# A change to a kernel

A Trainium2 kernel in raw Bass. Each change is traced through the code before it is run; then its result is given, and at the end why.

## The inputs

From the reference program:

~~~python
D_MODEL = 1024
BATCH = 1
SEQ = 512
DEPTH = 2
N_BRANCHES = 4
BRANCH_WIDTH = D_MODEL // 4
HEAD_DIM = 64
N_HEADS = BRANCH_WIDTH // HEAD_DIM
HGRN_CHUNK = 64
IDX_HEADS = 8
IDX_DIM = 32
TOPK_MAX = 256
Q_BLOCK = 128
ROPE_THETA = 10000.0
RWKV_W_LORA = 32
RWKV_A_LORA = 32
RWKV_V_LORA = 32
RWKV_G_LORA = 64
RWKV_COLS = 3 * BRANCH_WIDTH + RWKV_W_LORA + RWKV_A_LORA + RWKV_G_LORA
D_FF = 4 * D_MODEL
NORM_EPS = 1e-6
RWKV_GN_EPS = 64e-5
MASK_VALUE = -1e30
COL_SIZES = (
    BRANCH_WIDTH, BRANCH_WIDTH, BRANCH_WIDTH, BRANCH_WIDTH,
    BRANCH_WIDTH, BRANCH_WIDTH, BRANCH_WIDTH,
    IDX_HEADS * IDX_DIM, IDX_DIM, IDX_HEADS,
    RWKV_COLS,
    BRANCH_WIDTH, BRANCH_WIDTH, BRANCH_WIDTH, N_HEADS,
    N_BRANCHES * D_MODEL,
)
IN_COLS = sum(COL_SIZES)
kernel_name = 'hybrid_gated_hgrn2_dsa_rwkv7_fox'
F32 = jnp.float32
_drawn_inputs = setup_inputs
def setup_inputs(seed: int = 0) -> dict:
    key = jax.random.key(seed)
    ks = jax.random.split(key, 32)
    W = BRANCH_WIDTH
    def nrm(k, shape, scale):
        return scale * jax.random.normal(k, shape, F32)
    def gain(k, n):
        return 1.0 + nrm(k, (DEPTH, n), 0.02)
    return {
        'x': nrm(ks[0], (BATCH, SEQ, D_MODEL), 1.0),
        'norm_mix_pre': gain(ks[1], D_MODEL),
        'norm_mix_post': gain(ks[2], D_MODEL),
        'norm_mlp_pre': gain(ks[3], D_MODEL),
        'norm_mlp_post': gain(ks[4], D_MODEL),
        'w_in': nrm(ks[5], (DEPTH, D_MODEL, IN_COLS), D_MODEL ** -0.5),
        'w_branch': nrm(ks[6], (DEPTH, N_BRANCHES, W, D_MODEL), W ** -0.5),
        'w_out': nrm(ks[7], (DEPTH, D_MODEL, D_MODEL), D_MODEL ** -0.5),
        'hgrn_lb_logits': nrm(ks[8], (DEPTH, W), 1.0),
        'hgrn_norm_w': gain(ks[9], HEAD_DIM),
        'fox_f_bias': 2.0 + nrm(ks[10], (DEPTH, N_HEADS), 0.5),
        'rwkv_mu': jax.random.uniform(ks[11], (DEPTH, RWKV_COLS), F32),
        'rwkv_w0': -3.0 + nrm(ks[12], (DEPTH, W), 1.0),
        'rwkv_w2': nrm(ks[13], (DEPTH, RWKV_W_LORA, W), 0.5 * RWKV_W_LORA ** -0.5),
        'rwkv_a0': nrm(ks[14], (DEPTH, W), 0.5),
        'rwkv_a2': nrm(ks[15], (DEPTH, RWKV_A_LORA, W), RWKV_A_LORA ** -0.5),
        'rwkv_g2': nrm(ks[16], (DEPTH, RWKV_G_LORA, W), RWKV_G_LORA ** -0.5),
        'rwkv_k_k': 0.85 + nrm(ks[17], (DEPTH, W), 0.05),
        'rwkv_k_a': 1.0 + nrm(ks[18], (DEPTH, W), 0.05),
        'rwkv_r_k': nrm(ks[19], (DEPTH, N_HEADS, HEAD_DIM), 0.1),
        'rwkv_ln_w': gain(ks[20], W),
        'rwkv_ln_b': nrm(ks[21], (DEPTH, W), 0.02),
        'rwkv_v0': nrm(ks[22], (DEPTH - 1, W), 0.5),
        'rwkv_v1': nrm(ks[23], (DEPTH - 1, W, RWKV_V_LORA), W ** -0.5),
        'rwkv_v2': nrm(ks[24], (DEPTH - 1, RWKV_V_LORA, W), RWKV_V_LORA ** -0.5),
        'w_up': nrm(ks[25], (DEPTH, D_MODEL, D_FF), D_MODEL ** -0.5),
        'w_down': nrm(ks[26], (DEPTH, D_FF, D_MODEL), D_FF ** -0.5),
    }
def setup_inputs(seed=0):
    import zlib
    import numpy as np
    out = dict(_drawn_inputs(seed))
    spreads = {}
    factors = {'norm_mlp_pre': 2.72,
     'norm_mlp_post': 2.907,
     'hgrn_norm_w': 13.517,
     'rwkv_ln_w': 19.107,
     'rwkv_ln_b': 18.539,
     'norm_mix_post': 2.749,
     'fox_f_bias': 5.521,
     'rwkv_r_k': 4.058}
    for name, (base, spread) in spreads.items():
        noise = np.random.default_rng([zlib.crc32(name.encode()), seed]).standard_normal(out[name].shape)
        drawn = base * np.exp(spread * noise) if base else spread * noise
        out[name] = jnp.asarray(drawn.astype(out[name].dtype))
    for name, factor in factors.items():
        out[name] = (out[name] * factor).astype(out[name].dtype)
    return out
~~~

## The kernel

This version passes the check below. Parts that the changes do not touch are left out, as marked.

~~~python
import numpy as np
import concourse.bass as bass
from concourse import mybir
from contextlib import ExitStack
LAYERS, T, D = 2, 512, 1024
P = 128
KT = D // P
W = D // 4
HD = 64
H = W // HD
NT = T // P
FT = W // P
IH, IDIM, TOPK = 8, 32, min(256, T // 4)
# ... lines 14 to 40 left out
DENSE = [(name, i) + UNIT[name] for name, i0, i1 in ORDER for i in range(i0, i1)]
MLP0 = len(DENSE)
BANK0 = -MLP0 % 4
INDEX = {(n, i): k for k, (n, i, _, _) in enumerate(DENSE)}
# ... lines 45 to 70 left out
SLOT = [slot_of(c) for c in range(CHUNKS)]
# ... lines 72 to 77 left out
END, _n = [], 0
# ... lines 79 to 81 left out
def schedule():
    reach, taken, gated = {}, {}, {}
    at = 0
    def place(key, steps, limit):
        nonlocal at
        at = max(at, min(at + steps, END[INDEX[limit]]))
# ... lines 88 to 91 left out
        at = max(at, end)
# ... lines 93 to 95 left out
    for lv in range(8):
# ... lines 97 to 123 left out
        for lv in range(1, 7):
            for n in range(2):
                place(("c_level", c, lv, n), FILL["c_level"][n], ("gate2", 2))
        for i in range(3):
            place(("c_out", c, i), FILL["c_out"][i], ("gate2", 2))
# ... lines 129 to 137 stand in the diff
            place(("d_att", i, n), FILL["d_att"][n], ("gate3", 3))
            taken[("d_att", i, n)] = held
    all_of("branches", ("branch3", KT - 1))
    all_of("rest", ("out", KT - 1))
    return reach, taken, gated
# ... lines 143 to 149 stand in the diff
                ("foxb", 1), ("mu", 7), ("w0", 2), ("a0", 2), ("kk", 2), ("ka", 2), ("rk", 2), ("lnw", 2),
                ("lnb", 2), ("v0", 2), ("flag", 1)):
    PC[name] = _n
    _n += n
NPAR = _n
PAR = NPAR + 256 + 64 + 256
CC, _n = {}, 0
for name, n in (("ones", P), ("eps", 1), ("ident", P), ("blk", P), ("roth", P), ("roti", P), ("rep", P), ("reprot", P),
                ("cneg", P), ("slt", P), ("sle", P), ("sgt", P), ("sel", H), ("seg", T)):
    CC[name] = _n
    _n += n
NCON = _n
NHEAD = P + 1
LEVELS = [2 ** i for i in range(7)]
# ... lines 164 to 201 left out
        self.handle, self.name, self.per_layer, self.count = handle, name, per_layer, 0
    def at(self, layer, k):
        return self.handle, layer * self.per_layer + k
    def up(self, times=1):
        self.count += times
        return self.handle, 1
def trunk_kernel(nc, x_in, wproj, wmerge, wrest, par_in, con_in, mask_in, rope_in, out):
# ... lines 209 to 211 left out
    MUL, ADD, SUB = ALU.mult, ALU.add, ALU.subtract
    ctx = ExitStack()
    with ctx:
# ... lines 215 to 220 stand in the diff
        x = sb("x", [P, KT, T])
# ... lines 222 to 234 left out
        slab = sb("slab", [P, 20, FT * T])
# ... lines 236 to 244 left out
        con = sb("con", [P, NCON])
# ... lines 246 to 248 left out
        par = sb("par", [P, PAR])
# ... lines 250 to 254 left out
        lb = sb("lb", [P, 2, FT])
        col = sb("col", [P, 8, 8])
        rstd_t = sb("rstd_t", [P, NT])
        npre = sb("next_pre", [P, KT])
        v1st = sb("v1st", [P, FT, T])
        ps = [ctx.enter_context(nc.psum_tensor(f"bank{i}", [P, 512], f32)) for i in range(8)]
        def S(i, half=None):
            v = slab[:, i, :].rearrange("p (t n) -> p t n", t=FT)
            return v if half is None else v[:, half, :]
        def C(name, lo=0, hi=P, n=P):
            return con[lo:hi, CC[name]:CC[name] + n]
        def pcol(name, i=0, lo=0, hi=P):
            return par[lo:hi, PC[name] + i:PC[name] + i + 1]
        def gain_col(name, m):
            return npre[:, m:m + 1] if name == "npre" else pcol(name, m)
        def heads(ap):
            return ap.rearrange("p (h t) -> p h t", h=H)
        def over_heads(ap):
            return ap[:, None, :].to_broadcast([P, H, P])
        def halves(ap, n, half):
            return ap.rearrange("p (b two n) -> p b two n", two=2, n=n)[:, :, half, :]
        def packed(ap, n):
            return ap.rearrange("p (b n) -> p b n", n=n)
        def level_half(side, k, n, half):
            m = (side * len(LEVELS) + k) * P
            v = halves(msk[:, m:m + P], n, half)
            return v[:, None, :, :].to_broadcast([P, H, P // (2 * n), n])
# ... lines 282 to 289 left out
        v1w = par[:, NPAR + 256:NPAR + 320].rearrange("p (t n) -> p t n", t=FT)
        v2w = par[0:32, NPAR + 320:NPAR + 576]
# ... lines 292 to 303 left out
        par_loaded = signal("params_loaded", 32)
# ... lines 305 to 308 left out
        act_took = signal("act_took_dense", ACT0)
# ... lines 310 to 316 stand in the diff
        o_sq = signal("out_squared", KT + 4)
# ... lines 318 to 335 left out
        a_prep = signal("a_gate_logit_ready", 1)
        a_ln = signal("a_log_gate_ready", 1)
# ... lines 338 to 344 left out
        a_sc = signal("a_scores_ready", 8 * NT)
        a_sc_used = signal("a_scores_taken", 8 * NT)
# ... lines 347 to 374 left out
        at_o = signal("attention_taken", 2 * NT)
# ... lines 376 to 380 left out
        c_mix = signal("c_shifted", 7)
        c_act = signal("c_lora_hidden_ready", 1)
        c_lw = signal("c_lora_out_ready", 4)
        c_sg = signal("c_lora_out_taken", 4)
        c_kf = signal("c_key_factor_ready", 1)
        c_g = signal("c_gate_ready", 2)
        c_vh = signal("c_value_hidden_ready", 1)
        c_vhc = signal("c_value_hidden_copied", 1)
        c_vg = signal("c_value_gate_ready", 2)
        c_vgs = signal("c_value_gate_taken", 2)
# ... lines 391 to 393 left out
        c_kkv = signal("c_key_norm_ready", 1)
        c_kkr = signal("c_key_rnorm_ready", 1)
        c_ex = signal("c_exponents_ready", 1)
# ... lines 397 to 431 left out
        def _(sp):
# ... lines 433 to 484 left out
            for i in range(4):
                n, k0, k1 = i // 2, i % 2 * 4, i % 2 * 4 + 4
                sp.wait_ge(x_tiles.handle, LAYERS * 4 * KT + n * KT + k1)
# ... lines 488 to 490 left out
        def _(pe):
# ... lines 492 to 498 stand in the diff
                    mm(o_, stat[0], mov[1], start=False, stop=False)
# ... lines 500 to 518 left out
                def dense(place_):
# ... lines 520 to 566 left out
                def attention(which, q, k, v, pt):
                    base = 16 * which
                    def logits(p):
                        b, t = divmod(p, FT)
                        n = (b + 1) * P
                        if p:
                            pe.wait_ge(*at_mx.at(L, base + 2 * p))
                        last = which == 0
                        for side in range(2):
                            lo = side * HD
                            ins = mm(ps[4 + side][:, 0:n], q[lo:lo + HD, t, b * P:(b + 1) * P], k[lo:lo + HD, t, 0:n],
                                     start=True, stop=last)
                            if last:
                                ins.then_inc(*at_lg.up())
                        if not last:
                            for side in range(2):
                                mm(ps[4 + side][:, b * P:n], ident_r, cneg_r, start=False, stop=True).then_inc(*at_lg.up())
                    def transposed(i):
# ... lines 585 to 587 left out
                        for j in range(i // H + 1):
                            ins = pe.transpose(ps[6][:, j * P:(j + 1) * P], S(6 + i % 4 // 2, i % 2)[:, j * P:(j + 1) * P],
                                               C("ident"))
                        ins.then_inc(*at_tr.up())
                    def outputs(p):
                        b, t = divmod(p, FT)
                        pe.wait_ge(*at_pt.at(L, base + 2 * p + 2))
                        if t == 0 and (b >= 2 or which):
                            pe.wait_ge(*at_o.at(L, which * NT + b - 1))
                        o0 = b % 2 * 256 + t * P
                        for j in range(b + 1):
                            for side in range(2):
                                i, h = 2 * p + side, 2 * t + side
                                ins = mm(ps[7][side * HD:(side + 1) * HD, o0:o0 + P], v[:, j, h * HD:(h + 1) * HD],
                                         S(pt + i % 4 // 2, i % 2)[:, j * P:(j + 1) * P], start=j == 0, stop=j == b)
# ... lines 603 to 617 stand in the diff
                        if p:
                            outputs(p - 1)
                        dense(("bd"[which] + "_att", 2 * p + 1, 0))
                        transposed(2 * p + 1)
                        dense(("bd"[which] + "_att", 2 * p + 1, 1))
                    if which == 0:
                        pe.wait_ge(*c_act.at(L, 1))
                        pe.wait_ge(*par_loaded.at(L, 32))
# ... lines 626 to 676 left out
                AT = [slab[:, 16 + c // 2, (c % 2) * T:(c % 2 + 1) * T] for c in range(NT)]
                v_ = slab[:, 4, :].rearrange("p (c n) -> p c n", c=NT)
# ... lines 679 to 738 left out
                dense("C")
# ... lines 740 to 763 stand in the diff
                pe.wait_ge(*c_til.at(L, 1))
# ... lines 765 to 989 left out
        def _(act):
            fn = act.activation
            def link(ins, sig=act_step):
                ins.then_inc(*sig.up())
                act.wait_ge(*sig.at(L, sig.count))
            act.dma_start(par[:, 0:NPAR], par_in[0:1, :, 0:NPAR].rearrange("a p n -> (a p) n")).then_inc(par_first, 16)
            act.dma_start(con[:, 0:NHEAD], con_in[:, 0:NHEAD]).then_inc(ones_loaded, 16)
            act.preload_act_table(ACT.Ln)
            act.wait_ge(par_first, 16)
            def split_x(m, n, hi, gain):
                fn(hi[:, m, HALF[n]], x[:, m, HALF[n]], ACT.Copy, scale=gain_col(gain, m)).then_inc(*h_hi.up())
                return fn(xsq[:, m, HALF[n]], x[:, m, HALF[n]], ACT.Square)
            for n in range(2):
                for m in range(KT):
                    act.wait_ge(x_tiles.handle, n * KT + m + 1)
                    fn(u[0][:, m, HALF[n]], x[:, m, HALF[n]], ACT.Copy, scale=pcol("pre", m)).then_inc(h_hi.handle, 1)
                    for c in {(0, 0): ENTRY[0:2], (0, 4): ENTRY[2:3], (0, 7): ENTRY[3:4]}.get((n, m), ()):
# ... lines 1007 to 1013 stand in the diff
                def copy(o_, scale=1.0):
                    return lambda b_: fn(o_, b_, ACT.Copy, scale=scale)
                def tokens(slab_i, i):
                    return copy(slab[:, slab_i, i * T:(i + 1) * T])
                def tokens_rstd(slab_i, i):
                    def go(b_):
                        for n in range(2):
                            ins = fn(slab[:, slab_i, i * T + n * W:i * T + (n + 1) * W], b_[:, n * W:(n + 1) * W], ACT.Copy,
                                     scale=rstd_t[:, 2 * i + n:2 * i + n + 1])
# ... lines 1023 to 1036 left out
                def gate_free(n, m):
                    g = n * 2 + m // 4 - 1
                    if g >= 0:
                        n_, m_ = g // 2, g % 2 * 4 + m % 4
# ... lines 1041 to 1045 left out
                def take(place_):
                    take_steps(TAKEN_TO[place_], REACH[place_] - TAKE_LAG)
                def take_steps(steps, split_steps=0):
                    while place[0] < MLP0 and END[place[0]] <= steps:
                        d = place[0]
                        name, i, kind, by = DENSE[d]
                        c = CHUNK_OF[d]
                        if by == "act":
                            act.wait_ge(*dense_done.at(L, d + 1))
                            b_ = ps[(BANK0 + d) % 4][:, :]
                            if name.startswith("gate"):
                                gate_free(int(name[-1]), i)
                                ins = fn(tmp[:, i % 4, :], b_, ACT.Sigmoid)
                            else:
                                ins = to_sbuf[name](i)(b_)
                            ins.then_inc(*act_took.up())
                        elif name in ("af", "ag"):
                            act.wait_ge(*dve_took.at(L, TAKEN_BY["dve"][d]))
                            if name == "af":
                                forget(i)
                            elif name == "ag":
                                out_gate(i)
                        place[0] += 1
                        split_to(place[0])
                    while split_at[0] < MLP0 and END[split_at[0]] <= split_steps:
                        split_to(split_at[0] + 1)
# ... lines 1072 to 1077 left out
                def norm_hi(m):
                    act.wait_ge(*h_raw.at(L, m + 1))
                    fn(hn[0][:, m, :], tmp[:, m % 4, :], ACT.Copy).then_inc(*h_norm_hi.up())
# ... lines 1081 to 1085 left out
                def attention(which, pt):
# ... lines 1087 to 1093 left out
                    def exps(i):
                        n = (i // H + 1) * P
                        buf = S(6 + i % 4 // 2, i % 2)
                        act.wait_ge(*at_mx.at(L, base + i + 1))
                        fn(buf[:, 0:n], buf[:, 0:n], ACT.Exp, scale=-1.0, bias=col[:, 1, i % 4:i % 4 + 1],
# ... lines 1099 to 1122 stand in the diff
                        lora_taken(0, 4)
                        lora_taken(1, 5)
                        attn_out(which, NT - 1)
# ... lines 1126 to 1128 left out
                def lora_taken(i_, b):
                    act.wait_ge(*c_lw.at(L, i_ + 1))
                    t = i_ % FT
                    fn(S(2 + i_ // FT, t), ps[b][:, :], ACT.Sigmoid, bias=pcol("w0" if i_ < FT else "a0", t)).then_inc(*c_sg.up())
                def attn_out(which, b):
                    act.wait_ge(*at_pv.at(L, which * NT + b + 1))
                    if b == 0 and which:
                        act.wait_ge(*dense_done.at(L, INDEX[("branch1", KT - 1)] + 1))
# ... lines 1137 to 1144 stand in the diff
                split_to(INDEX[("aq", 0)] + 1)
                norm_rstd(1, 1, 5, bias=C("eps", n=1))
                act.wait_ge(*lb_in.at(L, 1))
                fn(col[:, 7, 0:4], col[:, 6, 0:4], ACT.Exp).then_inc(*lb_exp.up())
                split_to(INDEX[("aq", 1)] + 1)
                take_steps(END[INDEX[("aq", 0)]])
# ... lines 1151 to 1170 stand in the diff
                    if lv > 1:
                        act.wait_ge(*a_diff.at(L, lv))
                        fn(E, E, ACT.Exp).then_inc(*a_exp.up())
                    if lv == 3:
                        act.wait_ge(*a_kd.at(L, 1))
                        fn(slab[:, 6, :], slab[:, 2, :], ACT.Exp)
                        fn(slab[:, 19, :], slab[:, 19, :], ACT.Exp).then_inc(*a_kde.up())
                    take(("a_level", lv))
                act.wait_ge(*a_ops.at(L, 8))
                act.dma_start(slab[:, 1:3, :].rearrange("p a n -> p (a n)"), rope_in).then_inc(rope_in_.handle, 16)
# ... lines 1181 to 1202 left out
                fn(iw[:, :, :], ps[7][:, :].rearrange("p (t n) -> p t n", t=NT)[:, :, SM_IW:SM_IW + IH], ACT.Copy,
                   scale=1.0 / 16.0).then_inc(*b_iwc.up())
# ... lines 1205 to 1207 left out
                for b in range(1, NT):
                    for j in range(IH):
# ... lines 1210 to 1215 left out
                        take(("b_ix", n_ix - 1))
                take(("b_topk", TOPK // 8 - 3))
# ... lines 1218 to 1230 stand in the diff
                act.wait_ge(*c_sg.at(L, 4))
                for t in range(FT):
# ... lines 1233 to 1238 stand in the diff
                fn(slab[:, 8, :], slab[:, 1, :], ACT.Exp, scale=fade)
# ... lines 1240 to 1249 stand in the diff
                tmf = [slab[:, i, :] for i in (1, 2, 4)]
# ... lines 1251 to 1464 left out
        def _(dve):
            tt, ts, stt = dve.tensor_tensor, dve.tensor_scalar, dve.scalar_tensor_tensor
            def link(ins, sig=dve_step):
                ins.then_inc(*sig.up())
                dve.wait_ge(*sig.at(L, sig.count))
            dve.wait_ge(cleared, 1)
            dve.wait_ge(par_first, 16)
            for i, (n, k0, k1) in enumerate(X_PARTS):
                dve.wait_ge(x_loaded[i], 16)
                dve.sem_inc(x_tiles.handle, k1 - k0)
                for m in range(k0, k1):
# ... lines 1476 to 1478 left out
                    for at in {(0, 0): (0,), (0, 7): (2,)}.get((n, m), ()):
                        c = ENTRY[at]
                        dve.wait_ge(w_hi_done.handle, at + 1)
                        if at:
                            dve.wait_ge(w_split.handle, at)
                        tt(wchunk(1, SLOT[c]), wload(SLOT[c]), wchunk(0, SLOT[c]).bitcast(f32), SUB).then_inc(w_split.handle, 1)
            dve.wait_ge(once, ONCE)
            dve.tensor_copy(ident_r, C("ident"))
            dve.tensor_copy(cneg_r, C("cneg"))
            dve.tensor_copy(sel_r, C("sel", n=H)).then_inc(tables_rounded, 1)
            dve.wait_ge(masks_loaded, 16)
# ... lines 1490 to 1496 stand in the diff
                    if m >= 4:
                        dve.wait_ge(*h_norm.at(L, m - 3))
                    stt(tmp[:, m % 4, :], x[:, m, :], pcol("pre", m), rstd[:, :], MUL, MUL).then_inc(*h_raw.up())
                def norm_lo(m):
                    dve.wait_ge(*h_norm_hi.at(L, m + 1))
                    tt(hn[1][:, m, :], tmp[:, m % 4, :], hn[0][:, m, :].bitcast(f32), SUB).then_inc(*h_norm.up())
                def residual_enter(done, src, gain, part, split_gain, first, n, between={}):
# ... lines 1504 to 1506 left out
                    def scale(m):
# ... lines 1508 to 1529 left out
                def gated(place_):
                    gated_to(GATED_TO[place_])
# ... lines 1532 to 1548 left out
                def taken_raw(name, i):
                    d = INDEX[(name, i)]
                    b_ = ps[(BANK0 + d) % 4][:, :]
                    dve.wait_ge(*dense_done.at(L, d + 1))
                    if name == "aq":
                        ins = stt(S(0, i), b_, HD ** -0.5, rstd[:, :], MUL, MUL)
                    else:
                        ins = tt(S(2 if name == "af" else 3, i), b_, rstd[:, :], MUL)
                    ins.then_inc(*dve_took.up())
# ... lines 1558 to 1567 left out
                tt(col[:, 6, 2:4], lb1, col[:, 5, 0:2], SUB).then_inc(*lb_in.up())
# ... lines 1569 to 1575 left out
                link(stt(lb[:, 0, :], col[:, 7, 2:4], pcol("flag"), col[:, 5, 4:6], MUL, MUL))
                link(ts(lb[:, 1, :], lb[:, 0, :], -1.0, 1.0, MUL, ADD))
# ... lines 1578 to 1603 stand in the diff
                    bb, ee = blocks(b_, n), blocks(E, n)
                    nb = FT * T // (2 * n)
# ... lines 1606 to 1635 stand in the diff
                    elif lv == 3:
# ... lines 1637 to 1673 left out
                def scores(b):
                    return S(4 + (b - 1) // 2, (b - 1) % 2)[:, 0:(b + 1) * P]
# ... lines 1676 to 1690 left out
                def c_shift(i, s_, t):
                    src, dd = S(s_, t), S(2, t)
# ... lines 1693 to 1699 stand in the diff
                        tb = slice(b * P, (b + 1) * P)
                        tt(y[1][:, 1, :, tb], ps[7][:, b % 2 * 256:b % 2 * 256 + 256].rearrange("p (t n) -> p t n", t=FT),
                           y[0][:, 1, :, tb].bitcast(f32), SUB).then_inc(*at_o.up())
                    def probs(i):
                        n = (i // H + 1) * P
                        buf = S(6 + i % 4 // 2, i % 2)[:, 0:n]
                        dve.wait_ge(*at_ex.at(L, base + i + 1))
                        link(dve.reciprocal(col[:, 6, i % 4:i % 4 + 1], col[:, 2, i % 4:i % 4 + 1]))
                        ts(buf, buf, col[:, 6, i % 4:i % 4 + 1], None, MUL).then_inc(*at_p.up())
                    def masked(i):
                        b, h = divmod(i, H)
                        n = (b + 1) * P
                        buf = S(6 + i % 4 // 2, i % 2)[:, 0:n]
                        dve.wait_ge(*at_lg.at(L, base + i + 1))
                        if i >= 4:
                            dve.wait_ge(*at_tr.at(L, base + i - 3))
                        carry_wait()
# ... lines 1717 to 1735 stand in the diff
                            if p == 0:
                                dve.wait_ge(*act_took.at(L, TAKEN_BY["act"][INDEX[("cl", 0)]]))
                            c_shift(*between[p])
                        if p % FT == 0 and p:
                            out_lo(p // FT - 1)
                    out_lo(NT - 1)
                def top_k(masked, probs):
                    top = {1: col[:, 0, :], 2: col[:, 3, :], 3: col[:, 4, :]}
                    for r in range(TOPK // 8):
# ... lines 1745 to 1759 left out
                        carry_wait()
# ... lines 1761 to 1768 left out
                    for b in range(1, NT):
                        n = (b + 1) * P
# ... lines 1771 to 1777 stand in the diff
                    link(dve.tensor_tensor_scan(S(1, t), con[:, CC["seg"]:CC["seg"] + T], S(2, t), 0.0, MUL, ADD))
# ... lines 1779 to 1781 left out
                mid4 = mid.rearrange("p (t c) -> p t c", t=FT)
                fac4 = col[:, 4, :].rearrange("p (t c) -> p t c", t=FT)
                dve.tensor_copy(mid, cc[:, :, P // 2 - 1])
                link(dve.tensor_copy(end, cc[:, :, P - 1]))
                link(tt(cc, cc, mid[:, :, None].to_broadcast([P, FT * NT, P]), SUB))
# ... lines 1787 to 1801 stand in the diff
                    stt(S(0, t), S(12, t), pcol("rk", t), S(13, t), MUL, MUL).then_inc(*c_bsq.up())
                gated(("c_prep", 0))
                dve.wait_ge(*c_exd.at(L, 1))
                tt(slab[:, 6, :], slab[:, 6, :], slab[:, 12, :], MUL)
                dve.wait_ge(*c_kkr.at(L, 1))
# ... lines 1807 to 1818 left out
                dve.tensor_copy(heads(X_), over_heads(C("ident")))
                dve.tensor_copy(heads(XT_), over_heads(C("ident")))
                link(dve.tensor_copy(heads(PPs[1]), over_heads(C("ident"))))
# ... lines 1822 to 1849 left out
                        link(dve.tensor_copy(heads(PPs[(lv + 1) % 2]), over_heads(C("ident"))))
# ... lines 1851 to 1853 left out
                        dve.tensor_copy(heads(X_), over_heads(C("ident")))
                        dve.wait_ge(*c_u.at(L, c + 1))
                        dve.tensor_copy(heads(XT_), over_heads(C("ident")))
# ... lines 1857 to 1883 left out
                dve.wait_ge(*dense_done.at(L, INDEX[("branch0", KT - 1)] + 1))
# ... lines 1885 to 1887 left out
                stt(t5, f_, -1.0, f_, MUL, ALU.max).then_inc(*d_abs.up())
# ... lines 1889 to 1892 left out
                carry_wait()
                link(dve.tensor_tensor_scan(c5, C("ones", SM_F, SM_F + H, P)[:, 0:1].to_broadcast([H, T]), t5, 0.0, MUL, ADD))
# ... lines 1895 to 1901 stand in the diff
                def gather(total, n, k, sig):
                    return tt(total[:, HALF[n]], total[:, HALF[n]], tmp[:, k, HALF[n]], ADD).then_inc(*sig.up())
# ... lines 1904 to 1907 left out
                for k in range(1, 4):
                    dve.wait_ge(*o_sq.at(L, 5 + k))
                    gather(t0, 0, k, o_total if k == 3 else dve_step)
                    dve.wait_ge(*(o_total.at(L, 1) if k == 3 else dve_step.at(L, dve_step.count)))
# ... lines 1912 to 1947 left out
                v_ = xsq[:, 1, :]
# ... lines 1949 to 1995 left out
    par = np.zeros((LAYERS, P, PAR), np.float32)
# ... lines 1997 to 2024 left out
    con, msk, rope = constants()
# ... lines 2026 to 2035 left out
~~~

## The check

Each version is built for the chip and then run in the instruction-level simulator with its race detector on. The run must end, and the outputs must be finite and agree with the reference within bounds. A version can fail by a data race, a semaphore race, a deadlock, NaN or inf, wrong values, a read of memory that it has not written, or a refusal by the build. The simulator fills memory that was never written with NaN and refuses most reads of bytes that still belong to an earlier tile.

## Change 1, to the kernel above

~~~diff
--- before.py
+++ after.py
@@ -129,9 +129,9 @@
     for i in range(2):
         place(("c_norm", i), FILL["c_norm"], ("dv", 1))
     all_of("D", ("gate2", 3))
-    for i in range(3):
+    for i in range(4):
         place(("d_prep", i), FILL["d_prep"][i], ("gate3", 3))
-    taken[("d_prep", 2)] = at
+    taken[("d_prep", 3)] = at
     held = at
     for i in range(16):
         for n in range(2):
@@ -143,7 +143,7 @@
 TAKE_LAG, GATE_LAG = 4, 2
 FILL = {"a_level": (8, 8, 8, 8, 8, 8, 8, 8), "a_keys": 2, "a_chunk": 2, "a_norm": 4, "b_rope": (8, 4, 4, 3, 3, 3, 3), "b_ix": 1, "b_topk": (5, 6),
         "b_att": ((1, 1), (1, 0)), "c_start": 4, "c_prep": (16, 13), "c_mask": (1, 2), "c_level": (1, 1), "c_out": (1, 1, 1), "c_norm": 4,
-        "d_prep": (20, 10, 10), "d_att": (1, 1)}
+        "d_prep": (20, 10, 5, 5), "d_att": (1, 1)}
 REACH, TAKEN_TO, GATED_TO = schedule()
 PC, _n = {}, 0
 for name, n in (("pre", 8), ("post", 8), ("mpre", 8), ("mpost", 8), ("hgw", 1), ("lb0", 2), ("lb1", 2),
@@ -215,6 +215,13 @@
         def sb(name, shape, dt=f32):
             return ctx.enter_context(nc.sbuf_tensor(name, shape, dt))
         signals = []
+        def layers():
+            for L in range(LAYERS):
+                counts = [s_.count for s_ in signals]
+                yield L
+                if L + 1 < LAYERS:
+                    for s_, n in zip(signals, counts):
+                        s_.count = n
         def signal(name, per_layer):
             signals.append(Signal(ctx.enter_context(nc.semaphore(name)), name, per_layer))
             return signals[-1]
@@ -310,7 +317,7 @@
         dve_took = signal("dve_took_dense", DVE0 + 16 * QUARTERS)
         relu_done = signal("relu_ready", 8 * QUARTERS)
         hid_hi = signal("hidden_hi_ready", 8 * QUARTERS)
-        dve_step = signal("dve_step", 205)
+        dve_step = signal("dve_step", 204)
         act_step = signal("act_step", 9)
         in_sq = signal("entry_squared", 2 * KT)
         entry_added = signal("entry_squares_added", 1)
@@ -492,7 +499,7 @@
             pe.wait_ge(ones_loaded, 16)
             pe.wait_ge(cleared, 1)
             mm = pe.matmul
-            for L in range(LAYERS):
+            for L in layers():
                 step = [0]
                 def product3(o_, stat, mov, first, last):
                     mm(o_, stat[0], mov[0], start=first, stop=False)
@@ -603,15 +610,12 @@
                         if t == FT - 1:
                             ins.then_inc(*at_pv.up())
                     logits(0)
-                    if which == 1:
-                        dense(("d_prep", 2))
-                    if which == 0:
-                        dense(("b_topk", TOPK // 8 - 3))
-                        logits(1)
-                        dense(("b_topk", TOPK // 8 - 1))
+                    dense(("d_prep", 2) if which else ("b_topk", TOPK // 8 - 3))
+                    logits(1)
+                    dense(("d_prep", 3) if which else ("b_topk", TOPK // 8 - 1))
                     for p in range(8):
-                        if p + 1 < 8 and (which or p):
-                            logits(p + 1)
+                        if p + 2 < 8:
+                            logits(p + 2)
                         dense(("bd"[which] + "_att", 2 * p, 0))
                         transposed(2 * p)
                         dense(("bd"[which] + "_att", 2 * p, 1))
@@ -740,24 +744,27 @@
                 pe.wait_ge(*c_sg.at(L, 1))
                 lora_out(3, 4)
                 pe.wait_ge(*c_sg.at(L, 2))
-                pe.wait_ge(*c_mix.at(L, 3))
-                for t in range(FT):
-                    ins = mm(ps[5][0:32, :], v1w[:, t, :], S(14, t), start=t == 0, stop=t == 1)
-                ins.then_inc(*c_vh.up())
+                if L:
+                    pe.wait_ge(*c_mix.at(L, 3))
+                    for t in range(FT):
+                        ins = mm(ps[5][0:32, :], v1w[:, t, :], S(14, t), start=t == 0, stop=t == 1)
+                    ins.then_inc(*c_vh.up())
                 dense("c_start")
                 pe.wait_ge(*at_o.at(L, NT))
                 pe.wait_ge(*c_sg.at(L, 3))
-                pe.wait_ge(*c_vhc.at(L, 1))
-                for t in range(FT):
-                    mm(ps[6 + t][:, :], v2w[:, t * P:(t + 1) * P], S(11, 0)[0:32, :], start=True, stop=True)\
-                        .then_inc(*c_vg.up())
+                if L:
+                    pe.wait_ge(*c_vhc.at(0, 1))
+                    for t in range(FT):
+                        mm(ps[6 + t][:, :], v2w[:, t * P:(t + 1) * P], S(11, 0)[0:32, :], start=True, stop=True)\
+                            .then_inc(*c_vg.up())
                 pe.wait_ge(*c_sg.at(L, 4))
                 for t in range(FT):
                     pe.wait_ge(*c_sq.at(L, t + 1))
                     mm(ps[4 + t][:, :], C("blk"), S(5, t), start=True, stop=True).then_inc(*c_ss.up())
                 dense(("c_prep", 0))
                 for t in range(FT):
-                    pe.wait_ge(*c_vgs.at(L, 2))
+                    if L:
+                        pe.wait_ge(*c_vgs.at(0, 2))
                     pe.wait_ge(*c_bsq.at(L, 1 + t))
                     mm(ps[6 + t][:, :], C("blk"), S(0, t), start=True, stop=True).then_inc(*c_ss.up())
                 dense(("c_prep", 1))
@@ -1007,7 +1014,7 @@
                         act.wait_ge(w_arrived[SLOT[c]], 16)
                         fn(wchunk(0, SLOT[c]), wload(SLOT[c]), ACT.Copy).then_inc(w_hi_done.handle, 1)
                     fn(xsq[:, m, HALF[n]], x[:, m, HALF[n]], ACT.Square).then_inc(in_sq.handle, 1)
-            with act.Fori(0, LAYERS) as L:
+            for L in layers():
                 def hi_part(c, times=1):
                     act.wait_ge(w_arrived[SLOT[c]], L * (16 * LOADS[SLOT[c]]) + 16 * LOADED[c])
                     fn(wchunk(0, SLOT[c]), wload(SLOT[c]), ACT.Copy).then_inc(*w_hi_done.up(times))
@@ -1099,24 +1106,21 @@
                            accum_out=col[:, 2, i % 4:i % 4 + 1]).then_inc(*at_ex.up())
                     exps(0)
                     exps(1)
-                    if which == 1:
-                        take(("d_prep", 2))
-                    if which == 0:
-                        take(("b_topk", TOPK // 8 - 2))
-                        exps(2)
-                        exps(3)
-                        take(("b_topk", TOPK // 8 - 1))
+                    take(("d_prep", 2) if which else ("b_topk", TOPK // 8 - 2))
+                    exps(2)
+                    exps(3)
+                    take(("d_prep", 3) if which else ("b_topk", TOPK // 8 - 1))
                     for p in range(8):
                         transposed(2 * p)
-                        if p + 1 < 8 and (which or p):
-                            exps(2 * p + 2)
-                            exps(2 * p + 3)
-                        elif p + 1 == 8 and which == 0:
+                        if p + 1 == 8 and which == 0:
                             act.wait_ge(*c_mix.at(L, 1))
                             fn(S(15, 0)[0:32, :], S(15, 0)[0:32, :], ACT.Tanh).then_inc(*c_act.up())
                         if p % FT == 0 and p:
                             attn_out(which, p // FT - 1)
                         transposed(2 * p + 1)
+                        if p + 2 < 8:
+                            exps(2 * p + 4)
+                            exps(2 * p + 5)
                     if which == 0:
                         fn(S(15, 0)[64:128, :], S(15, 0)[64:128, :], ACT.Sigmoid)
                         act.wait_ge(*c_mix.at(L, 7))
@@ -1137,8 +1141,8 @@
                     fn(y[0][:, 1, :, b * P:(b + 1) * P], ps[7][:, b % 2 * 256:b % 2 * 256 + 256].rearrange("p (t n) -> p t n", t=FT),
                        ACT.Copy).then_inc(*y_hi.up())
                 act.wait_ge(*h_ready.at(L, 2 * KT))
-                act.dma_start(par[:, :], par_in[bass.ds(L, 1)].rearrange("a p n -> (a p) n")).then_inc(par_loaded.handle, 16)
-                act.dma_start(npre[:, :], par_in[bass.ds(act.snap(L * -1 + (LAYERS - 1)), 1), :, PC["pre"]:PC["pre"] + KT]
+                act.dma_start(par[:, :], par_in[L:L + 1].rearrange("a p n -> (a p) n")).then_inc(par_loaded.handle, 16)
+                act.dma_start(npre[:, :], par_in[LAYERS - 1 - L:LAYERS - L, :, PC["pre"]:PC["pre"] + KT]
                               .rearrange("a p n -> (a p) n")).then_inc(par_loaded.handle, 16)
                 par_loaded.count += 32
                 act.preload_act_table(ACT.Ln)
@@ -1151,20 +1155,22 @@
                 split_to(INDEX[("ag", 0)] + 1)
                 act.preload_act_table(ACT.Ln)
                 act.wait_ge(*a_prep.at(L, 1))
-                fn(S(2), S(2), ACT.Ln).then_inc(*a_ln.up())
+                for t in range(FT):
+                    ins = fn(S(2, t), S(2, t), ACT.Ln, bias=lb[:, 0, t:t + 1])
+                ins.then_inc(*a_ln.up())
                 take("A0")
                 act.wait_ge(*rstd_tr.at(L, 1))
                 fn(rstd_t[:, :], ps[7][:, :].rearrange("p (t n) -> p t n", n=P)[:, :, 0], ACT.Copy).then_inc(*rstd_col.up())
-                for m in range(4):
-                    norm_hi(m)
-                take_steps(END[INDEX[("ag", 0)]])
-                for m in range(4, KT):
-                    norm_hi(m)
-                take_steps(END[INDEX[("ag", 1)]])
+                norm_hi(0)
                 act.preload_act_table(ACT.Exp)
                 E = slab[:, 5, :]
                 act.wait_ge(*a_diff.at(L, 1))
                 fn(E, E, ACT.Exp).then_inc(*a_exp.up())
+                for m in range(1, 5):
+                    norm_hi(m)
+                take_steps(END[INDEX[("ag", 1)]])
+                for m in range(5, KT):
+                    norm_hi(m)
                 take("A")
                 take(("a_level", 0))
                 for lv in range(1, 8):
@@ -1218,13 +1224,14 @@
                 attention(0, 0)
                 lora_taken(2, 6)
                 lora_taken(3, 4)
-                act.wait_ge(*c_vh.at(L, 1))
-                fn(S(11, 0)[0:32, :], ps[5][0:32, :], ACT.Copy).then_inc(*c_vhc.up())
+                if L:
+                    act.wait_ge(*c_vh.at(0, 1))
+                    fn(S(11, 0)[0:32, :], ps[5][0:32, :], ACT.Copy).then_inc(*c_vhc.up())
                 for t in range(FT):
                     fn(S(5, t), S(13, t), ACT.Square, scale=pcol("kk", t)).then_inc(*c_sq.up())
-                for t in range(FT):
-                    act.wait_ge(*c_vg.at(L, t + 1))
-                    fn(S(6, t), ps[6 + t][:, :], ACT.Sigmoid, bias=pcol("v0", t)).then_inc(*c_vgs.up())
+                for t in range(FT) if L else ():
+                    act.wait_ge(*c_vg.at(0, t + 1))
+                    fn(S(9, t), ps[6 + t][:, :], ACT.Sigmoid, bias=pcol("v0", t)).then_inc(*c_vgs.up())
                 take("C")
                 for t in range(FT):
                     fn(S(4, t), S(13, t), ACT.Copy, scale=pcol("kk", t))
@@ -1233,6 +1240,9 @@
                     ins = fn(S(0, t), S(3, t), ACT.Identity, scale=pcol("ka", t), bias=col[:, 5, 6 + t:7 + t])
                 ins.then_inc(*c_kf.up())
                 act.preload_act_table(ACT.Ln)
+                act.wait_ge(*c_kkv.at(L, 1))
+                link(fn(slab[:, 5, :], slab[:, 5, :], ACT.Ln))
+                fn(slab[:, 5, :], slab[:, 5, :], ACT.Exp, scale=-0.5).then_inc(*c_kkr.up())
                 act.wait_ge(*c_ex.at(L, 1))
                 fade = float(np.exp(-0.5))
                 fn(slab[:, 6, :], slab[:, 1, :], ACT.Exp, scale=-fade)
@@ -1240,10 +1250,8 @@
                 fn(slab[:, 7, :], slab[:, 2, :], ACT.Exp, scale=-fade)
                 fn(col[:, 3, :], col[:, 4, :], ACT.Exp, scale=-fade).then_inc(*c_exd.up())
                 split_to(INDEX[("gate1", 4)] + 1)
-                act.wait_ge(*c_kkv.at(L, 1))
-                link(fn(slab[:, 5, :], slab[:, 5, :], ACT.Ln))
-                fn(slab[:, 5, :], slab[:, 5, :], ACT.Exp, scale=-0.5).then_inc(*c_kkr.up())
-                fn(v1st[:, :, :].rearrange("p t n -> p (t n)"), slab[:, 14, :], ACT.Copy)
+                if L == 0:
+                    fn(v1st[:, :, :].rearrange("p t n -> p (t n)"), slab[:, 14, :], ACT.Copy)
                 take("c_start")
                 take(("c_prep", 0))
                 take(("c_prep", 1))
@@ -1490,7 +1498,7 @@
             NM = 2 * len(LEVELS) * P
             dve.tensor_copy(msk[:, :], slab[:, 16:18, :].rearrange("p a n -> p (a n)")[:, 0:NM]).then_inc(masks_ready, 1)
             dve.wait_ge(masks_ready, 1)
-            with dve.Fori(0, LAYERS) as L:
+            for L in layers():
                 def carry_wait():
                     dve.sem_inc(carrier, 1)
                 def norm_raw(m):
@@ -1578,26 +1586,14 @@
                 taken_raw("aq", 0)
                 dve.wait_ge(*a_sig.at(L, 2))
                 for t in range(FT):
-                    ins = ts(S(2, t), S(2, t), lb[:, 1, t:t + 1], lb[:, 0, t:t + 1], MUL, ADD)
-                link(ins)
-                ts(slab[:, 2, :], slab[:, 2, :], 2.0 ** -63, None, ALU.max).then_inc(*a_prep.up())
+                    ins = ts(S(2, t), S(2, t), lb[:, 1, t:t + 1], 2.0 ** -63, MUL, ALU.max)
+                ins.then_inc(*a_prep.up())
                 for t in range(FT):
                     ins = ts(S(1, t), S(1, t), lb[:, 1, t:t + 1], None, MUL)
                 ins.then_inc(*a_ops.up())
                 link(dve.memset(st[:, :, :], 0.0), a_st)
                 taken_raw("aq", 1)
-                for m in range(KT):
-                    norm_raw(m)
-                    if m:
-                        norm_lo(m - 1)
-                    if m == 3:
-                        taken_raw("ag", 0)
-                        dve.wait_ge(*a_ln.at(L, 1))
-                        for t in range(FT):
-                            carry_wait()
-                            link(dve.tensor_tensor_scan(S(2, t), con[:, CC["seg"]:CC["seg"] + T], S(2, t), 0.0, MUL, ADD))
-                norm_lo(KT - 1)
-                taken_raw("ag", 1)
+                norm_raw(0)
                 b_, E, q_, k_ = (slab[:, i, :] for i in (2, 5, 0, 1))
                 AT = [slab[:, 16 + c // 2, (c % 2) * T:(c % 2 + 1) * T] for c in range(NT)]
                 def exponents(n):
@@ -1606,30 +1602,49 @@
                     beta = bb[:, :, 0, n - 1:n].to_broadcast([P, nb, n])
                     tt(ee[:, :, 0, :], beta, bb[:, :, 0, :], SUB)
                     tt(ee[:, :, 1, :], bb[:, :, 1, :], beta, SUB).then_inc(*a_diff.up())
-                def operands(lv):
+                def decayed(lv):
                     n = LEVELS[lv]
-                    exponents(n)
                     dve.wait_ge(*a_exp.at(L, lv + 1))
                     ee = blocks(E, n)
                     tt(ee[:, :, 0, :], ee[:, :, 0, :], blocks(k_, n)[:, :, 0, :], MUL)
                     tt(ee[:, :, 1, :], ee[:, :, 1, :], blocks(q_, n)[:, :, 1, :], MUL).then_inc(*a_ops.up())
-                operands(0)
+                dve.wait_ge(*a_ln.at(L, 1))
+                for t in range(FT):
+                    carry_wait()
+                    link(dve.tensor_tensor_scan(S(2, t), con[:, CC["seg"]:CC["seg"] + T], S(2, t), 0.0, MUL, ADD))
+                taken_raw("ag", 0)
+                exponents(LEVELS[0])
+                for m in (1, 2):
+                    norm_raw(m)
+                    norm_lo(m - 1)
+                decayed(0)
+                for m in (3, 4):
+                    norm_raw(m)
+                    norm_lo(m - 1)
+                taken_raw("ag", 1)
+                norm_raw(5)
+                norm_lo(4)
+                for c in range(NT):
+                    dve.wait_ge(*a_sc.at(L, c + 1))
+                    tt(heads(AT[c]), heads(ps[4 + c][:, :]), over_heads(C("ident")), MUL).then_inc(*a_sc_used.up())
+                for m in (6, 7):
+                    norm_raw(m)
+                    norm_lo(m - 1)
+                norm_lo(KT - 1)
                 dve.wait_ge(*a_sig.at(L, 4))
                 tt(slab[:, 3, :], slab[:, 3, :], slab[:, 19, :], MUL)
                 bc = b_.rearrange("p (b n) -> p b n", n=P)
-                for lv in range(8):
+                for lv in range(1, 8):
                     for c in range(NT):
                         dve.wait_ge(*a_sc.at(L, lv * NT + c + 1))
-                        if lv == 0:
-                            tt(heads(AT[c]), heads(ps[4 + c][:, :]), over_heads(C("ident")), MUL).then_inc(*a_sc_used.up())
-                        else:
-                            carry_wait()
-                            n_ = LEVELS[lv - 1]
-                            dve.copy_predicated(halves(AT[c], n_, 1).rearrange("p (h b) n -> p h b n", h=H),
-                                                level_half(0, lv - 1, n_, 1), packed(ps[4 + c][:, 0:256], n_)
-                                                .rearrange("p (h b) n -> p h b n", h=H)).then_inc(*a_sc_used.up())
-                    if 0 < lv < 7:
-                        operands(lv)
+                        carry_wait()
+                        n_ = LEVELS[lv - 1]
+                        dve.copy_predicated(halves(AT[c], n_, 1).rearrange("p (h b) n -> p h b n", h=H),
+                                            level_half(0, lv - 1, n_, 1), packed(ps[4 + c][:, 0:256], n_)
+                                            .rearrange("p (h b) n -> p h b n", h=H)).then_inc(*a_sc_used.up())
+                    if lv < 7:
+                        exponents(LEVELS[lv])
+                        decayed(lv)
                     if lv == 1:
                         tt(slab[:, 19, :].rearrange("p (b n) -> p b n", n=P), bc[:, :, P - 1:P].to_broadcast([P, FT * NT, P]), bc, SUB)\
                             .then_inc(*a_kd.up())
@@ -1693,7 +1708,7 @@
                     tt(dd[:, 1:T], src[:, 0:T - 1], src[:, 1:T], SUB)
                     link(ts(dd[:, 0:1], src[:, 0:1], -1.0, None, MUL))
                     link(stt(src, dd, pcol("mu", 2 * i + t), src, MUL, ADD), c_mix)
-                def softmax(which, bias, between=(), around=None):
+                def softmax(which, bias, around, between=()):
                     base = 16 * which
                     def out_lo(b):
                         dve.wait_ge(*y_hi.at(L, which * NT + b + 1))
@@ -1717,19 +1732,14 @@
                         dve.tensor_tensor_reduce(out=buf, in0=ps[4 + i % 2][:, 0:n], in1=bias(b, h, n), scale=-HD ** -0.5,
                                                  scalar=3e38, op0=ADD, op1=ALU.min, accum_out=col[:, 1, i % 4:i % 4 + 1])\
                             .then_inc(*at_mx.up())
-                    if around:
-                        around(masked, probs)
-                    else:
-                        masked(0)
-                        masked(1)
-                        gated(("d_prep", 1))
+                    around(masked, probs)
                     for p in range(8):
-                        for i in (2 * p, 2 * p + 1):
-                            if i >= 4 or not around:
-                                probs(i)
-                        if p + 1 < 8 and (p or not around):
-                            masked(2 * p + 2)
-                            masked(2 * p + 3)
+                        if 0 < p < 7:
+                            probs(2 * p + 2)
+                            probs(2 * p + 3)
+                        if p + 2 < 8:
+                            masked(2 * p + 4)
+                            masked(2 * p + 5)
                         for i in (2 * p, 2 * p + 1):
                             gated(("bd"[which] + "_att", i, 1))
                         if p < len(between):
@@ -1771,7 +1781,8 @@
                         sc = scores(b)
                         ins = ts(sc, sc, -2e38, NEG, ALU.is_gt, MUL)
                     link(ins)
-                softmax(0, lambda b, h, n: C("cneg") if b == 0 else scores(b), ((3, 15, 0),) + tuple((i, 12 + i, t) for i in (2, 1, 0) for t in range(FT)), top_k)
+                softmax(0, lambda b, h, n: C("cneg") if b == 0 else scores(b), top_k,
+                        ((3, 15, 0),) + tuple((i, 12 + i, t) for i in (2, 1, 0) for t in range(FT)))
                 dve.wait_ge(*c_sg.at(L, 2))
                 for t in range(FT):
                     carry_wait()
@@ -1787,15 +1798,17 @@
                 tt(slab[:, 2, :], slab[:, 1, :], slab[:, 2, :], SUB)
                 link(tt(col[:, 4, :], end, mid, SUB))
                 gated_to(REACH["c_start"])
-                dve.wait_ge(*c_vgs.at(L, 2))
-                link(tt(fac4[:, :, 0:NT - 1], fac4[:, :, 0:NT - 1], mid4[:, :, 1:NT], ADD))
-                link(tt(slab[:, 7, :], v1st[:, :, :].rearrange("p t n -> p (t n)"), slab[:, 14, :], SUB))
-                link(stt(slab[:, 7, :], slab[:, 6, :], pcol("flag"), slab[:, 7, :], MUL, MUL))
-                link(tt(slab[:, 14, :], slab[:, 14, :], slab[:, 7, :], ADD), c_ex)
+                link(tt(fac4[:, :, 0:NT - 1], fac4[:, :, 0:NT - 1], mid4[:, :, 1:NT], ADD), c_ex)
                 dve.wait_ge(*c_ss.at(L, 2))
                 for t in range(FT):
                     ins = ts(S(5, t), ps[4 + t][:, :], 1e-24, None, ALU.max)
                 ins.then_inc(*c_kkv.up())
+                if L:
+                    v_, old, gate = slab[:, 14, :], slab[:, 10, :], slab[:, 9, :]
+                    link(tt(old, v1st[:, :, :].rearrange("p t n -> p (t n)"), v_, SUB))
+                    dve.wait_ge(*c_vgs.at(0, 2))
+                    link(tt(old, gate, old, MUL))
+                    link(tt(v_, v_, old, ADD))
                 dve.wait_ge(*c_kf.at(L, 1))
                 link(tt(slab[:, 13, :], slab[:, 13, :], slab[:, 0, :], MUL))
                 for t in range(FT):
@@ -1895,7 +1908,16 @@
                 split(c5, *(v[SM_F:SM_F + H, :] for v in cum), d_c)
                 gated(("d_prep", 0))
                 dve.wait_ge(*d_bcu.at(L, H))
-                softmax(1, lambda b, h, n: S(14 + h // 2, h % 2)[:, 0:n])
+                def first_heads(masked, probs):
+                    masked(0)
+                    masked(1)
+                    gated(("d_prep", 1))
+                    masked(2)
+                    masked(3)
+                    gated(("d_prep", 2))
+                    for i in range(4):
+                        probs(i)
+                softmax(1, lambda b, h, n: S(14 + h // 2, h % 2)[:, 0:n], first_heads)
                 gated("branches")
                 split_merged(KT - 2)
                 split_merged(KT - 1)
~~~

### Trace

1. Hunks in order.
 - `schedule`/`FILL`: `d_prep` has four places (20, 10, 5, 5; the sum stays 40), and `taken` moves to `("d_prep", 3)`.
 - `layers()`: a Python generator that saves every `Signal.count`, yields L, and restores the counts between layers.
 - `dve_step`: declared 205, now 204 per layer.
 - PE: `for L in layers()`; attention logits run two pairs ahead in banks 4 and 5; `c_vh` and `c_vg` work (banks 5, 6, 7) only `if L`.
 - ACT: `for L in layers()`; `exps` order; parameter DMA with Python indices; `a_ln` with a `lb` bias; `norm_hi` order; `c_vhc` and `c_vgs` only `if L`, the gate now in S(9); `c_kkr` work moved before the `c_ex` wait; `v1st` copied only at L == 0.
 - DVE: `for L in layers()`; a clamp folded into one `ts` with one link fewer; level 0 separated from levels 1 to 7 and mixed with the norm; `softmax` with `around`; value mix only `if L`, in slabs 9, 10 and 14; `first_heads`.

2. `layers()`. PE, ACT and DVE each trace two layers. After layer 0 the generator does `s_.count = n`, so a signal's count in layer 1 starts again at its value on entry. After layer 1 the counts remain. This is build-time state only; no instruction is issued between layers and no semaphore changes.
 `at` returns `layer * self.per_layer + k`. The hardware semaphore is never reset per layer, so layer 1's thresholds are right only if layer 0 really made `per_layer` increments. That gives a test for every signal touched by an `if L`.

3. Signals inside `if L`: `c_vh` (1), `c_vhc` (1), `c_vg` (2), `c_vgs` (2). Layer 0 makes no increments, and the waits are written `at(0, ...)`: `c_vg.at(0, t + 1)` asks 1 and 2, `c_vgs.at(0, 2)` asks 2, `c_vhc.at(0, 1)` and `c_vh.at(0, 1)` ask 1. The layer-1 increments reach those values. These four close.

4. `c_ex`: declared 1. The old increment was on the value add to slab 14; the new one is on `link(tt(fac4..., mid4...), c_ex)`, outside any `if L`. It makes one per layer, so it closes.

5. `dve_step`, the default signal of `link`. Does each layer still make the same number?
 - Clamp: `link(ins)` removed, and the new `ts` increments `a_prep` alone: minus 1.
 - Scans: two links, moved, unchanged.
 - `probs`: one link each. `first_heads` takes i = 0 to 3, and the loop takes 2p+2 and 2p+3 for p = 1 to 6, giving 4 to 15. That is 16, as before.
 - Old value mix: `link(tt(fac4...))`, `link(tt(slab[:, 7...` and `link(stt(slab[:, 7...` were three on `dve_step`; the fourth was on `c_ex`. All three are gone from the default signal: minus 3.
 - New value mix: `link(tt(old, v1st...))`, `link(tt(old, gate, old, MUL))` and `link(tt(v_, v_, old, ADD))` carry the default signal, under `if L:`: plus 3 in layer 1, plus 0 in layer 0.
 Layer 1 makes 205 - 1 - 3 + 3 = 204, matching the new constant. Layer 0 makes 205 - 1 - 3 = 201. The old loop was a runtime `Fori` tracing one body, so 205 held for both of its layers and the unprinted lines add equally to both.

6. Following that into layer 1. At the end of layer 0 the semaphore stands at 201, and every layer-0 wait `at(0, count)` was met by its own increment. The count goes back to 0. The first default link in layer 1 raises count to 1 and issues `dve.wait_ge(*sig.at(1, 1))`, a wait for 204 + 1 = 205. The instruction just linked takes the semaphore from 201 to 202.
 Can anything else supply the three missing increments? The printed users of `dve_step` are `link` and `gather`, both issued by DVE behind this wait. Nothing in `layers()` issues a `sem_inc`. DVE is blocked at the latest on `link(stt(lb[:, 0, :], ...))`, and every engine that needs DVE's later signals blocks behind it.

7. `act_step` by the same test. ACT's `link(fn(slab[:, 5, :], ..., ACT.Ln))` is moved, not made conditional; its declared 9 stands. No ACT link is under `if L`. It closes.

8. Attention with two pairs ahead. PE `logits(p)` waits `at_mx` at base + 2p. For p = 2 it needs 4: `masked(0)` to `masked(3)`, all issued by `first_heads` before the loop. DVE `masked(4)` waits `at_tr` base + 1, from `transposed(0)`, which PE issues after `logits(2)` and which needs `probs(0)`, already done. Middle trip p = 3: `logits(5)` needs 10 maxima, up to `masked(9)`, issued by DVE at p = 2. Last: p = 5 issues `logits(7)`, needing `masked(13)` from DVE p = 4. `exps(2p + 4)` on ACT follows `transposed(2p + 1)`. No cycle in `which == 1`; for `which == 0` the `top_k` body is partly left out.

9. Gate lines with L = 0 skipped. PE's matmul into `ps[6 + t]` no longer waits `c_vgs`. Bank 6's earlier reader is `lora_taken(2, 6)`, covered by the `c_sg` 3 wait; bank 7's is the attention output, covered by `at_o.at(L, NT)`. Bank 5's reader `lora_taken(1, 5)` is covered by `c_sg` 2. These close.

10. `a_ln`: `Ln(S(2, t) + lb[:, 0, t])` with a `[P, 1]` bias, which the Trainium skill allows for ACTIVATE. `lb[:, 0]` was written by a linked DVE instruction well before `a_prep`, which ACT waits on. The value is max(lb1·f, 2^-63) + lb0, positive and equal to the old one to rounding. It closes.

11. `c_kkr` before `c_ex` on ACT: DVE issues the `c_ex` link before `c_kkv`, and `c_kkv` needs only `c_ss` 2 from PE. ACT already waited `c_kkv` before `take("c_start")`. No new cycle.

12. Level 0 on DVE now waits `a_sc` 1 to 4 before `norm_raw(6)`. Whether PE needs all of `h_norm` before its level-0 scores lies in lines left out; that stays open. The value gate and the value mix write slabs 9 and 10 only in layer 1, after the wait of step 6, so a conflict from these writes cannot come first.

13. Weighing: step 6 is certain on every schedule. Layer 0 gives 201 increments of `dve_step` where layer 1's thresholds assume 204, so DVE waits for 205 while its own queue can reach only 202. No printed line shows an earlier data fault in layer 0, and the possible cycle of step 12 would be the same class. The forecast is a hang early in layer 1.

Verdict before the run: it deadlocks (chance of passing: 4 in 100).

### Result

The version failed with a data race.

~~~text
PsumBankConflict: PSUM bank conflict (core 0): DVE READ(bank7) and the earlier PE WRITE(bank7) both use PSUM bank 7, partitions 0-31, and nothing orders them: the earlier instruction is PE instruction #1321 and engine DVE is only synchronized with PE instructions through #1308.
Prior Instruction I-3262 :  PE Matmult out=[dt.float32@bank7_set+256:[[512, 64], [1, 128]]] in=[dt.float32@slab_set+128:[[20480, 128], [1, 128]], dt.float32@slab_set+10496:[[20480, 128], [1, 64]]] start_tensor_calc=False stop_tensor_calc=True tile_size=(128, 64) tile_position=(0, 0) 
Current Instruction I-17797 : DVE TensorTensor wait:S[attention_hi_ready]>=1 out=[dt.float32r@y_lo_set+1024:[[2048, 128], [512, 2], [1, 128]]] in=[dt.float32@bank7_set:[[512, 128], [1, 256]], dt.float32@y_hi_set+1024:[[2048, 128], [512, 2], [1, 128]]] op=AluOpType.subtract  update:S[attention_taken]++1
~~~

## Trying a fix

DVE's `out_lo(0)` reads bank 7, columns 0-255, after `attention_hi_ready` 1. PE #1321 is `outputs(2)`, `which == 0`, b = 1, t = 0, writing at +256 in the same bank; DVE knows PE only through #1308. `outputs` takes no `at_o` wait for b = 1, and for b = 2 or 3 only the count of block b - 2. Formerly `probs(6)` followed `out_lo(0)`, and PE's transpose 6, which likely waits for it, held `outputs(2)` back. The change issues `probs(2p + 2)` before `out_lo`. Each block must wait for its predecessor's DVE read; the PE wait supplies that for both attentions without undoing the lookahead. Steps 5 and 6 also hold: layer 0 lacks three `dve_step` increments. They are supplied where the value mix is skipped.

~~~diff
--- before.py
+++ after.py
@@ -600,6 +600,6 @@
                         b, t = divmod(p, FT)
                         pe.wait_ge(*at_pt.at(L, base + 2 * p + 2))
-                        if t == 0 and (b >= 2 or which):
-                            pe.wait_ge(*at_o.at(L, which * NT + b - 1))
+                        if t == 0 and (b or which):
+                            pe.wait_ge(*at_o.at(L, which * NT + b))
                         o0 = b % 2 * 256 + t * P
                         for j in range(b + 1):
@@ -1810,4 +1810,7 @@
                     link(tt(old, gate, old, MUL))
                     link(tt(v_, v_, old, ADD))
+                else:
+                    dve.sem_inc(dve_step.handle, 3)
+                    dve_step.up(3)
                 dve.wait_ge(*c_kf.at(L, 1))
                 link(tt(slab[:, 13, :], slab[:, 13, :], slab[:, 0, :], MUL))
~~~

`outputs(2)` now needs `out_lo(0)`, at the end of DVE's p = 2; its inputs, `logits(4)`, transposes 4 and 5 and `outputs(1)`, are already issued by PE, so no cycle appears. The same pattern closes blocks 2 and 3. `dve_step` makes 204 in layer 0, and layer 1 starts at 205. The risk is a fault hidden behind this early stop, most likely in slabs 9 and 10 of layer 1 or in unprinted waits of the second attention. Chance of passing: 70 in 100.

The patched version passed the check.

The pass confirms that the patched build has neither the race nor a hang in either layer; the version was not run on a chip. The patch cures both faults and keeps the lookahead. The new wait holds a block's first write, and the PE instructions queued behind it, until DVE has read the previous block. The `dve_step` hunk was not tested alone. "`outputs` takes no `at_o` wait for b = 1" holds for `which == 0`; for `which == 1` it waits for count 4. The `probs(6)` wait was a guess at left-out lines.

## Why change 1 failed

The deciding rule is in the Trainium skill's PSUM page: TensorE writing and VectorE reading one bank and quadrant at once collide even on disjoint columns, unarbitrated, with an error and wrong data. On the chip the fault shows only when the two accesses overlap in time. Before the change, DVE's program order and a later PE transpose likely kept them apart.

A semaphore that is never reset must receive the increments that the next layer's thresholds assume, skipped work included.

The trace in hindsight. Step 8 went wrong. It ran the new attention order only for cycles ("No cycle in `which == 1`") and never asked who still reads bank 7 when `outputs` writes it. Step 13 then said "No printed line shows an earlier data fault in layer 0". Setting the moved `probs(2 * p + 2)` against `out_lo(p // FT - 1)` and the guard `b >= 2 or which` would have shown that no printed wait of PE keeps `outputs(2)` behind `out_lo(0)`.

The hang of steps 5 and 6 recounts correctly: layer 0 makes 201, and layer 1 first waits for 205. It is a second fault, in layer 1, so the layer-0 race is met first; the hang itself was not run. The patched version lacks it: where layer 0 skips the value mix, it adds 3 to the semaphore and to the count, and 204 holds in both layers.

To carry over. When a change moves work ahead of a PSUM read on one engine, check whether that order was what kept another engine's next write out of the same bank and quadrant, disjoint columns included. A counting fault in a later layer does not excuse skipping the bank check in the first.
